# A change to a kernel

A Trainium2 kernel in raw Bass. Each change is traced through the code before it is run; then its result is given, and at the end why.

## The inputs

From the reference program:

~~~python
D_MODEL = 1024
BATCH = 1
SEQ = 512
DEPTH = 4
N_MIXERS = 3
EXPAND = 2
D_INNER = EXPAND * D_MODEL
POOL_WINDOWS = (2, 4, 8, 16)
N_POOL_GROUPS = len(POOL_WINDOWS)
POOL_GROUP = D_INNER // N_POOL_GROUPS
CONV_WIDTH = 3
N_HEADS = 16
QK_NOPE_DIM = 128
QK_ROPE_DIM = 64
V_HEAD_DIM = D_INNER // N_HEADS
Q_LORA_RANK = 384
KV_LORA_RANK = 256
MLA_IN_DIM = Q_LORA_RANK + KV_LORA_RANK + QK_ROPE_DIM + D_INNER
ATTN_SCALE = (QK_NOPE_DIM + QK_ROPE_DIM) ** -0.5
ROPE_BASE = 10000.0
Q_BLOCK = 128
NORM_EPS = 1e-6
MAX_POS_OFFSET = 1024
N_POOL = (DEPTH + 2) // 3
N_CONV = (DEPTH + 1) // 3
N_MLA = DEPTH // 3
DEPTH_2 = 2
CHUNK = 64
EPS = 1e-6
ROPE_THETA = 10000.0
SB_HEAD_DIM = 64
SB_WIDTH = D_MODEL // 2
SB_HEADS = SB_WIDTH // SB_HEAD_DIM
DF_HEAD_DIM = 64
DF_WIDTH = D_MODEL - SB_WIDTH
DF_HEADS = DF_WIDTH // (2 * DF_HEAD_DIM)
MIX_WIDTH = SB_WIDTH + DF_WIDTH
PROJ_WIDTH = 3 * SB_WIDTH + 3 * DF_WIDTH
D_FF = 4 * D_MODEL
_drawn_inputs = setup_inputs
def setup_inputs(seed=0):
    out = dict(first_inputs(seed))
    for name, value in second_inputs(seed + 1).items():
        if name != "x":
            out[name + "_2"] = value
    return out
def setup_inputs(seed=0):
    import zlib
    import numpy as np
    out = dict(_drawn_inputs(seed))
    spreads = {}
    factors = {'pool_scale': 3.173,
     'mla_norm': 8.0,
     'mla_q_norm': 8.0,
     'mla_kv_norm': 8.0,
     'attn_norm_2': 4.046,
     'subln_norm_2': 7.638,
     'lam_q2_2': 8.0,
     'mlp_norm_2': 3.677,
     'final_norm_2': 2.827}
    for name, (base, spread) in spreads.items():
        noise = np.random.default_rng([zlib.crc32(name.encode()), seed]).standard_normal(out[name].shape)
        drawn = base * np.exp(spread * noise) if base else spread * noise
        out[name] = __import__('jax').numpy.asarray(drawn.astype(out[name].dtype))
    for name, factor in factors.items():
        out[name] = (out[name] * factor).astype(out[name].dtype)
    return out
~~~

## The kernel

This version passes the check below. Parts that the changes do not touch are left out, as marked.

~~~python
import itertools
import math
from contextlib import ExitStack
import numpy as np
import concourse.bass as bass
from concourse import mybir
F32 = mybir.dt.float32
F32R = mybir.dt.float32r
I32 = mybir.dt.int32
ALU = mybir.AluOpType
ACT = mybir.ActivationFunctionType
AXX = mybir.AxisListType.X
S = 512
NT = 8
WN = 1024
NRAW = 4
NSPLIT = 3
# ... lines 18 to 38 left out
C_ID, C_ONE, C_CAUS, C_CHUNK, C_INV, C_CNT, C_SGN, C_EPS = (
# ... lines 40 to 44 left out
GR = (((2, 3), 896, 384), ((1,), 512, 384), ((0,), 0, 512))
# ... lines 46 to 53 left out
    ('wo', 0, 1), ('wo', 0, 2), ('wo', 0, 3), ('wo', 1, 0), ('wo', 1, 1), ('wo', 1, 2), ('wo', 1, 3))
LAYER_BANKS = (
    0, 1, 2, 3, 4, 0, 1, 2, 3, 1, 0, 4, 2, 3, 0, 1, 4, 2, 3, 0, 1, 2, 4, 3, 0, 0, 3, 4, 1, 2, 0, 1, 2, 3, 4, 0, 1,
# ... lines 57 to 62 stand in the diff
class Quiet:
    def said(self, *a, **k):
        return self
# ... lines 66 to 70 left out
        self.do = handle
        self.sems = sems
        self.past = {}
    def wait_ge(self, name, value):
        if value > self.past.get(name, 0):
            self.past[name] = value
            self.do.wait_ge(self.sems[name], value)
class Counts:
# ... lines 79 to 83 left out
    def mark(self, name, *results, by=1):
        self.total[name] += by
        for r in results:
            assert r not in self.value or r[0] in ("accfree", "wfree", "stored", "dup"), r
            self.value[r] = (name, self.total[name])
        return self.sems[name], by
    def at(self, *result):
        if self.known is None:
            return "act", 0
        return self.known[result]
def unit_table(D):
    units, index, lows = [], {}, False
    def add(key, src, ncol, dup=False):
# ... lines 97 to 99 left out
    def low(on):
        flips.append((len(units), on))
# ... lines 102 to 172 left out
        for at, now in flips:
# ... lines 174 to 179 left out
    def add(key, i=None):
# ... lines 181 to 244 left out
def program(nc, D, out):
    ctx = ExitStack()
    with ctx:
# ... lines 248 to 252 left out
        YH = [sb(f"yh{i}", S, F32R) for i in range(8)]
        YL = [sb(f"yl{i}", S, F32R) for i in range(8)]
        G = [sb(f"g{i}", S, F32R) for i in range(20)]
        SETS = [[sb(f"s1{i}", 1280), sb(f"s2{i}", 1280), sb(f"pth{i}", 1280, F32R), sb(f"ptl{i}", 1280, F32R)]
                for i in range(2)]
        S1, S2, PTH, PTL = SETS[0]
        raw = [sb(f"raw{i}", WN) for i in range(NRAW)]
        WH = [sb(f"wh{i}", WN, F32R) for i in range(NSPLIT)]
        WL = [sb(f"wl{i}", WN, F32R) for i in range(NSPLIT)]
        TF = [sb(f"t{i}", S + PAD) for i in range(4)]
        R = sb("r", S)
        OB = sb("ob", S)
        ACC = sb("acc", S)
# ... lines 266 to 269 left out
        onesr = sb("onesr", 128, F32R)
        trir = sb("trir", 128, F32R)
# ... lines 272 to 280 left out
        ident = const[:, C_ID:C_ID + 128]
        ones = const[:, C_ONE:C_ONE + 128]
        m_caus = const[:, C_CAUS:C_CAUS + 128]
        m_chunk = const[:, C_CHUNK:C_CHUNK + 128]
        m_before, m_after = OB[:, 0:128], OB[:, 128:256]
# ... lines 286 to 290 left out
        def temp(*key):
            n = temps[key][0]
            return TF[n][:, PAD:PAD + S]
        def shifted(key, d):
            return TF[temps[key][0]][:, PAD - d:PAD + S - d]
        place = {}
        def ps(*key):
            return PS[place.get(key, 0)]
# ... lines 299 to 301 left out
        def sqk(p):
            q0, ql_, k0, k1 = (YH[2], YL[2], YH[3], YL[3]) if p == 1 else G[8:12]
            return (q0, (YL[1], YH[1], YH[2], YH[3])[p]), ql_, (k0, k1)
# ... lines 305 to 308 left out
        SA, SL, SBH, SBL = SETS[0]
        GA, GB, DFH, DFL = SETS[1]
# ... lines 311 to 314 left out
        QF = (X1[:, 0:S], X1[:, S:2 * S], X2[:, 0:S])
        Z3 = (S2[:, 0:S], S2[:, S:2 * S], X2[:, S:2 * S])
        KVF = (S1[:, 0:S], S1[:, S:2 * S])
        PROB = (S1, X1)
        CD, CR2 = X1[:, 0:S], X1[:, S:2 * S]
        POS, TURNS = X2[:, 0:S], X2[:, S:2 * S]
        vh, vl = SETS[1][2], SETS[1][3]
        PZ = (S1[:, 0:S], S1[:, S:2 * S], S2[:, 0:S], S2[:, S:2 * S])
        CV = (S1[:, 0:S], S1[:, S:2 * S])
        CB = (S2[:, 0:S], S2[:, S:2 * S])
        R1 = SETS[1][0][:, 0:S]
        XT = [(b[:, 0:S], b[:, S:2 * S]) for b in (SL, GA, GB)] + [(COS[:, :], SIN[:, :])]
# ... lines 327 to 332 stand in the diff
            return ("acc", use, {"kv": 1, "q": 2}.get(use, 7 if isinstance(use, int) else 0))
        NORMS = ("pool_norm0", "conv_norm", "mla_norm", "pool_norm1", "attn_norm0", "mlp_norm0", "attn_norm1",
                 "mlp_norm1")
        def pe_program(handle, c):
# ... lines 337 to 339 left out
            def use(i, key):
                if ring[1][i] is not None:
                    pe.wait_ge(*at("psfree", *ring[1][i]))
# ... lines 343 to 355 left out
                return pe.do.matmul(o, ll, rh_, start=False, stop=stop)
            def gemm8(key, h, l, ready=None, norm=None):
                n = unit[key]
# ... lines 359 to 365 stand in the diff
                    cc = slice(k * 128, k * 128 + 128)
                    mm = mm3(b[:, :], wh[:, cc], wl[:, cc], h[k][:, :], l[k][:, :], k == 0, k == 7)
                mm.then_inc(*mark("group", ("mm",) + key, ("wfree", n)))
            def xgemm(st, *key, first=False, norm=None):
                gemm8(key, XH, XL, (lambda k: ("xl", st, k)) if first else None, norm)
            def out_proj(name, rb, first=0):
                for m in range(first, 8):
# ... lines 373 to 378 stand in the diff
                    *mark("group", ("mm", "rs", use), ("accfree", use)))
            def row_squares(use, src=None):
                b = bank("rr", use)
                src = ACC if src is None else src
                for i in range(4):
                    mm = pe.do.matmul(b[:, i:i + 1], src[:, i * 128:i * 128 + 128], ones[:, 0:1], start=True, stop=True)
                mm.then_inc(*mark("group", ("mm", "rr", use), ("accfree", use)))
            def first_pair(st, keys, rows):
# ... lines 387 to 395 left out
                for key, n, (wh, wl), b in zip(keys, ns, ws, bs):
# ... lines 397 to 400 left out
                    mm.then_inc(*mark("group", ("mm",) + key, ("wfree", n)))
            def opening():
# ... lines 403 to 425 left out
                for k in range(8):
                    pe.wait_ge(*at("xl", 0, k))
                    for u in range(2):
                        mm = part(u, k, WH[u], XL, stop=k == 7)
                        if k == 7:
                            mm.then_inc(*mark("group", ("mm",) + keys[u], ("wfree", u)))
            def pool_layer(j, st):
                for g in range(4):
                    if j == 0 and g == 0:
# ... lines 435 to 441 stand in the diff
                        n = unit["grp", j, g, i2]
                        wh, wl = unit_ready(n)
                        for ii in range(2):
# ... lines 445 to 451 left out
                            mm.then_inc(*mark("group", ("mm", "grp", j, g, 2 * i2 + ii), ("wfree", n)))
                    if g % 2:
                        out_proj(f"po{j}", g // 2)
            def conv_layer():
# ... lines 456 to 464 stand in the diff
                        out_proj("co", i2 // 4)
            def turn_probs(src, key):
                for kbs, k0, n in TP:
                    b = bank("tp", *key, kbs[0])
                    at0 = 0
                    for kb in kbs:
                        for qb in range(kb, 4):
                            mm = pe.do.transpose(b[:, at0:at0 + 128],
                                                 src[:, OFF[qb] + kb * 128:OFF[qb] + kb * 128 + 128], ident)
                            at0 += 128
                    mm.then_inc(*mark("group", ("mm", "tp") + key + (kbs[0],)))
            def weigh_v(key, col, PH, PL, VH, VL):
# ... lines 477 to 480 left out
                mm.then_inc(*mark("group", ("mm", "pv") + key))
            def mla_layer():
                def q_up(key, n, cols):
# ... lines 484 to 488 left out
                    mm.then_inc(*mark("group", ("mm",) + key, ("wfree", n)))
                def k_up(h, n, c0):
# ... lines 491 to 495 left out
                    mm.then_inc(*mark("group", ("mm", "kn", h), ("wfree", n)))
# ... lines 497 to 503 left out
                def v_pair(h, halves=range(2)):
                    n = unit["vk", h]
                    wh, wl = unit_ready(n)
                    for half in halves:
# ... lines 508 to 514 left out
                        mm.then_inc(*mark("group", ("mm", "vv", h, half), ("wfree", n)))
# ... lines 516 to 525 left out
                def scores(h):
# ... lines 527 to 534 left out
                    rope(b01[:, 128:384], h, 1).then_inc(*mark("group", ("mm", "sc", h, 16)))
                    rope(b2[:, 0:384], h, 2).then_inc(*mark("group", ("mm", "sc", h, 32)))
                    rope(b3[:, :], h, 3).then_inc(*mark("group", ("mm", "sc", h, 34)))
# ... lines 538 to 543 left out
                def out_part(m, ks):
# ... lines 545 to 551 left out
                    if ks[-1] == 7:
                        mm.then_inc(*mark("group", ("mm", "mo", 1, m), ("wfree", n)))
# ... lines 554 to 609 left out
            def second_layer(l):
                st = 4 + 2 * l
                def v_part(which, part, half):
                    n = unit["v", l, which, part, half]
                    wh, wl = unit_ready(n)
                    for tb in range(4):
# ... lines 616 to 629 left out
                        if done:
                            mm.then_inc(*mark("group", *done))
                def norms():
# ... lines 633 to 635 left out
                    if l == 0:
                        b = bank("rs", "ob")
                        pe.wait_ge(*at("obsq", 7))
                        pe.do.matmul(b[:, :], ones, OB[:, :], start=True, stop=True).then_inc(
# ... lines 640 to 644 left out
                def sb_scores(h):
# ... lines 646 to 651 left out
                    pe.wait_ge(*at("ones"))
# ... lines 653 to 660 left out
                        b = ps("ss", l, h, kbs[0])
# ... lines 662 to 667 left out
                def sb_between(h):
                    for n, (kbs, k0, width) in enumerate(GR):
# ... lines 670 to 680 left out
                        mm.then_inc(*mark("group", ("mm", "sb", l, h, kbs[0])))
                def sb_pv(h):
# ... lines 683 to 690 left out
                    mm.then_inc(*mark("group", ("mm", "pv", l, "s", h)))
                def df_scores(h, base):
# ... lines 693 to 695 left out
                    for qb in DF_QBS[base]:
# ... lines 697 to 699 left out
                        lo, hi = slice(0, 64), slice(64, 128)
# ... lines 701 to 706 left out
                    mm.then_inc(*mark("group", ("mm", "ds", l, h, base)))
# ... lines 708 to 718 left out
                def wo(half, m, parts=(0, 1, 2, 3)):
# ... lines 720 to 727 left out
                    if parts[-1] == 3:
                        mm.then_inc(*mark("group", ("mm", "wo", l, half, m), ("wfree", n)))
# ... lines 730 to 765 left out
            def turn_x(tb, half):
# ... lines 767 to 771 left out
                mm.then_inc(*mark("group", ("mm", "ox", tb, half)))
            def last_product():
                for half in range(2):
                    bs = [bank("ft", half, tb) for tb in range(4)]
                    for kps in ((0,), (1,), (2, 3)) if half else ((0,), (1,), (2,), (3,)):
# ... lines 777 to 781 left out
                        for i, tb in steps:
# ... lines 783 to 788 left out
                            if k == 7:
                                done = [("mm", "ft", half, tb)] + ([("wfree", n) for n in ns] if tb == 3 else [])
                                mm.then_inc(*mark("group", *done))
                        if kps[-1] < 3:
                            mm.then_inc(*mark("group", ("wfree", ns[0])))
# ... lines 794 to 806 left out
        def own_temp(e, at, *key):
            before = temps[key][1]
            if before is not None:
# ... lines 810 to 812 left out
        def act_program(handle, c):
# ... lines 814 to 816 left out
            def weights(n):
                while made[0] <= min(n, len(units) - 1):
# ... lines 819 to 824 left out
                    if dup:
                        hv = h[:, 0:2 * ncol].rearrange("p (k d c) -> p k d c", d=2, c=64)
                        rv = r[:, 0:ncol].rearrange("p (k c) -> p k c", c=64)
                        act.do.activation(hv[:, :, 0, :], rv, ACT.Copy)
                        act.do.activation(hv[:, :, 1, :], rv, ACT.Copy).then_inc(*mark("whi", ("whi", k)))
                    else:
                        act.do.activation(h[:, 0:ncol], r[:, 0:ncol], ACT.Copy).then_inc(*mark("whi", ("whi", k)))
# ... lines 832 to 834 left out
            def high(dst, src, need, done, scale=None):
                act.wait_ge(*at(*need))
                if scale is None:
                    act.do.activation(dst, src, ACT.Copy).then_inc(*mark("act", done))
                else:
                    act.do.activation(dst, src, ACT.Copy, scale=scale).then_inc(*mark("act", done))
            def square(use, k, src, need):
                act.wait_ge(*at(*need))
                if k == 0:
                    if acc_before(use):
                        act.wait_ge(*at(*acc_before(use)))
                    act.do.activation(ACC[:, :], src, ACT.Square).then_inc(*mark("act", ("acc", use, 0)))
                else:
                    t = own_temp(act, at, "sq", use, k)
# ... lines 849 to 854 stand in the diff
                    act.do.activation(t, b[:, :], ACT.Ln, scale=1.0 / n).then_inc(
                        *mark("act", ("root", use), ("psfree", "rs", use)))
                else:
                    act.do.activation(t, b[:, :], ACT.Sqrt, bias=eps, scale=1.0 / n).then_inc(
                        *mark("act", ("root", use), ("psfree", "rs", use)))
                if log:
                    dst = own_temp(act, at, "rs", *use[1:])
# ... lines 862 to 864 left out
            def root_rows(use, col):
                b = ps("rr", use)
                act.wait_ge(*at("mm", "rr", use))
                act.do.activation(small[:, col + 4:col + 8], b[:, 0:4], ACT.Sqrt, bias=eps, scale=1.0 / 1024).then_inc(
                    *mark("act", ("rootr", use), ("psfree", "rr", use)))
            def x_high(st, m):
                high(XH[m][:, :], x[m][:, :], ("x", st, m), ("xh", st, m), vcol(NORMS[st], m))
# ... lines 872 to 875 left out
            def load():
                act.do.preload_act_table_set("sqrt_and_others")
                act.wait_ge(*at("vec"))
                for m in range(8):
                    act.wait_ge(*at("xin", m))
                    act.do.activation(XH[m][:, :], x[m][:, :], ACT.Copy, scale=vcol("pool_norm0", m)).then_inc(
# ... lines 882 to 892 left out
            def y_high(name, rb, k, src, need, rows=slice(0, 128), done=None):
                if rb:
                    act.wait_ge(*at("mm", name, rb - 1, 7))
                high(YH[k][rows, :], src, need, done or ("yh", name, rb, k))
# ... lines 897 to 923 left out
            def conv_layer(done):
                for i2 in range(8):
                    for i in (2 * i2, 2 * i2 + 1):
# ... lines 927 to 930 left out
                        act.wait_ge(*at("ch", i))
                        if i > 1:
                            act.wait_ge(*at("cb", i - 2))
                        act.do.activation(CV[i % 2], temp("ch", i), ACT.Copy, scale=vcol("conv_w2", i)).then_inc(
# ... lines 935 to 964 left out
            def mla_layer(done):
# ... lines 966 to 968 left out
                def rope_high(h):
# ... lines 970 to 974 left out
                    act.do.activation(RQ[1][64:128, :], t[64:128, :], ACT.Copy).then_inc(*mark("act", ("rqh", h)))
# ... lines 976 to 1084 left out
            def between(m):
                square(4, m, x[m][:, :], ("x", "mid", m))
                act.wait_ge(*at(*(("acc", 4, 0) if m == 0 else ("sqt", 4, m))))
                act.do.activation(x[m][:, :], x[m][:, :], ACT.Copy, scale=vcol("final_norm", m)).then_inc(
# ... lines 1089 to 1096 left out
            def second_layer(l, done):
# ... lines 1098 to 1123 left out
                def plain(nm, p):
                    qs, _, ks = sqk(p)
                    t = temp("pj", l, nm, p)
                    if p > 1:
                        act.wait_ge(*at("mm", "ss", l, 3 if p == 2 else 5, 0))
                    if nm == "sk":
                        high(ks[0][0:64, :], t[0:64, :], ("pj", l, nm, p), ("plhx", l, p))
                        high(ks[1][64:128, :], t[64:128, :], ("pj", l, nm, p), ("plh", l, nm, p))
# ... lines 1132 to 1134 left out
                    high(qs[1][:, :], t, ("pj", l, nm, p), ("plh", l, nm, p))
# ... lines 1136 to 1146 left out
                    swap(l, nm, h, ps(nm, l, h), ("mm", nm, l, h))
                def rot(nm, h):
                    if h == 2:
                        act.wait_ge(*at("mm", "ss", l, 3, 0) if nm == "dq" else at("mm", "ds", l, 0, 16))
                    if h == 3:
                        act.wait_ge(*at("mm", "ds", l, 1, 16))
                    high(dqk(h)[0 if nm == "dq" else 1][0][:, :], temp("t1", l, nm, h), ("t1", l, nm, h),
                         ("t1h", l, nm, h))
                def soft(h):
                    if h:
                        act.wait_ge(*at("bpl", l, h - 1, 0))
                    for kbs, k0, n in GR:
                        act.wait_ge(*at("mm", "ss", l, h, kbs[0]))
                        act.do.activation(SA[:, k0:k0 + n], ps("ss", l, h, kbs[0])[:, 0:n], ACT.Abs).then_inc(
                            *mark("act", ("abs", l, h, kbs[0])))
                    for kbs, k0, n in GR:
                        act.wait_ge(*at("abs", l, h, kbs[0]))
                        act.do.activation(SA[:, k0:k0 + n], SA[:, k0:k0 + n], ACT.Exp, scale=-1.0).then_inc(
                            *mark("act", ("sexp", l, h, kbs[0])))
                    for kbs, k0, n in GR:
# ... lines 1167 to 1172 stand in the diff
                    for kbs, k0, n in GR:
                        high(SBH[:, k0:k0 + n], SA[:, k0:k0 + n], ("kept", l, h, kbs[0]), ("kph", l, h, kbs[0]))
                def weights_of(h):
                    act.wait_ge(*at("mm", "sb", l, h, 0))
                    for kbs, k0, n in GR:
                        act.wait_ge(*at("logw", l, h, kbs[0]))
                        act.do.activation(SA[:, k0:k0 + n], SA[:, k0:k0 + n], ACT.Exp).then_inc(
                            *mark("act", ("wexp", l, h, kbs[0])))
                        high(SBH[:, k0:k0 + n], SA[:, k0:k0 + n], ("wexp", l, h, kbs[0]), ("bph", l, h, kbs[0]))
                def sb_tail(h):
# ... lines 1183 to 1185 left out
                    high(YL[p][64 * e:64 * e + 64, :], ps("pv", l, "s", h)[64:128, :], ("mm", "pv", l, "s", h),
                         ("pvtail", l, h))
                def sb_out(h):
                    p, e = h // 2, h % 2
                    rr = slice(64 * e, 64 * e + 64)
                    high(YH[p][rr, :], ps("pv", l, "s", h)[0:64, :], ("pvsum", l, h), ("yh", "wo", l, p, e))
                def df_exp(h, base):
# ... lines 1193 to 1202 left out
                    free = [("psfree", "ds", l, h, qb, m) for qb in qbs if qb != 1 for m in range(2)]
                    exps(blocks, base, 0.125, ("neg", l, h, base)).then_inc(*mark("act", ("exp", l, h, base), *free))
                def df_turn(h):
                    turn_high(DFH, (l, h), None, ("mm", "pv", l, "d", h - 1) if h else None)
                def df_out(h):
# ... lines 1208 to 1212 left out
                    act.do.activation(OB[:, :], ps("pv", l, "d", h)[:, :], ACT.Copy).then_inc(
                        *mark("act", ("oc", l, h), ("psfree", "pv", l, "d", h)))
# ... lines 1215 to 1217 left out
                def df_high(h):
                    if h in (1, 2):
                        act.wait_ge(*at("mm", "ds", l, h + 1, 16))
                    high(YH[4 + h][:, :], OB[:, :], ("on", l, h), ("yh", "wo", l, 4 + h))
# ... lines 1222 to 1230 left out
                plain("sq", 0)
                taking('v', l, 0, 1, 0)
# ... lines 1233 to 1238 stand in the diff
                turned("dq", 0)
                v_high(0, 1)
# ... lines 1241 to 1244 left out
                taking('sq', l, 1)
                rot("dk", 0)
# ... lines 1247 to 1252 stand in the diff
                sb_tail(0)
                turned("dk", 1)
# ... lines 1255 to 1262 left out
                turned("dk", 2)
                taking('dq', l, 1)
# ... lines 1265 to 1270 stand in the diff
                rot("dk", 2)
                v_high(1, 1)
# ... lines 1273 to 1277 left out
                df_exp(1, 34)
                v_high(1, 0)
                taking('dq', l, 2)
# ... lines 1281 to 1286 stand in the diff
                turned("dq", 2)
                df_root(0)
                turned("dq", 3)
# ... lines 1290 to 1300 left out
                df_turn(1)
                df_exp(2, 34)
                double(2)
# ... lines 1304 to 1309 stand in the diff
                df_root(1)
                keep(4)
                sb_tail(3)
# ... lines 1313 to 1317 left out
                df_high(1)
                weights_of(4)
                df_out(2)
# ... lines 1321 to 1326 stand in the diff
                taking('wo', l, 0, 0)
                plain("sk", 3)
                sb_out(4)
                df_exp(3, 16)
                double(3)
                weights_of(5)
                df_root(2)
# ... lines 1334 to 1339 stand in the diff
                df_out(3)
                sb_out(5)
                taking('wo', l, 0, 3)
                taking('wo', l, 0, 2)
# ... lines 1344 to 1349 stand in the diff
                taking('wo', l, 1, 0)
                sb_out(6)
                weights_of(7)
# ... lines 1353 to 1375 left out
                for qd in range(4):
                    for i in range(8):
# ... lines 1378 to 1383 left out
                        if l == 1 and qd == 3:
                            act.wait_ge(*at("mm", "ox", i // 2, i % 2))
                            act.do.activation(XT[i // 2][i % 2], ps("ox", i // 2, i % 2)[:, :], ACT.Copy).then_inc(
                                *mark("act", ("xt", i // 2, i % 2), ("psfree", "ox", i // 2, i % 2)))
# ... lines 1388 to 1396 left out
            for half in range(2):
                for kp in range(4):
                    taking("f2t", half, kp)
                for tb in range(4):
# ... lines 1401 to 1403 left out
                    if half:
# ... lines 1405 to 1410 left out
                        act.do.activation(o, o, ACT.Copy, scale=sc(28, tb)).then_inc(*mark("act", ("o", tb, 0)))
        def dve_program(handle, c):
# ... lines 1413 to 1415 left out
            def mine():
                return "dve", c.total["dve"]
            def weights(n):
                while made[0] <= min(n, len(units) - 1):
# ... lines 1420 to 1425 left out
                    r, h, lo = raw[k % NRAW], WH[k % NSPLIT], WL[k % NSPLIT]
                    if dup:
                        hv = h[:, 0:2 * ncol].rearrange("p (k d c) -> p k d c", d=2, c=64)
                        lv = lo[:, 0:2 * ncol].rearrange("p (k d c) -> p k d c", d=2, c=64)
                        rv = r[:, 0:ncol].rearrange("p (k c) -> p k c", c=64)
                        dve.do.tensor_tensor(lv[:, :, 0, :], rv, f(hv[:, :, 0, :]), ALU.subtract)
                        dve.do.tensor_tensor(lv[:, :, 1, :], rv, f(hv[:, :, 1, :]), ALU.subtract).then_inc(
                            *mark("wlo", ("wlo", k)))
                    else:
                        dve.do.tensor_tensor(lo[:, 0:ncol], r[:, 0:ncol], f(h[:, 0:ncol]), ALU.subtract).then_inc(
# ... lines 1436 to 1438 left out
            def low(dst, src, h, need, *done):
                dve.wait_ge(*at(*need))
                dve.do.tensor_tensor(dst, src, f(h), ALU.subtract).then_inc(*mark("dve", *done))
            def low_scaled(dst, src, h, scale, need, *done):
# ... lines 1443 to 1448 stand in the diff
            def recip_rows(use, *done):
                dve.wait_ge(*at("rootr", use))
                dve.do.reciprocal(small[:, 0:4], small[:, 4:8]).then_inc(*mark("dve", *done))
            def scaled(dst, st, key, *done):
                dve.wait_ge(*at("mm", *key))
                dve.wait_ge(*at("rstd", st))
                dve.do.tensor_tensor(dst, ps(*key)[:, :], R[:, :], ALU.mult).then_inc(
                    *mark("dve", ("psfree",) + key, *done))
            def x_low(st, m):
                low_scaled(XL[m][:, :], x[m][:, :], XH[m][:, :], vcol(NORMS[st], m), ("xh", st, m), ("xl", st, m))
            def add_out(m, key, *done):
                dve.wait_ge(*at("mm", *key))
                dve.do.tensor_tensor(x[m][:, :], ps(*key)[:, :], x[m][:, :], ALU.add).then_inc(
                    *mark("dve", ("psfree",) + key, *done))
            def out_proj(name, rb, st=None, first=0):
                for m in range(first, 8):
                    taking(name, rb, m)
                    add_out(m, (name, rb, m), ("x", name, rb, m) if st is None else ("x", st, m))
                    if st is not None and st != "mid" and st < 8:
# ... lines 1468 to 1471 left out
            def load():
# ... lines 1473 to 1476 left out
                    if m == 1:
                        weights(1)
                weights(2)
# ... lines 1480 to 1486 stand in the diff
                sc_name = f"pool_scale{j}"
                for g in range(4):
                    w = 2 ** (g + 1)
                    for i in range(4):
# ... lines 1491 to 1500 left out
                        for d in range(g + 1):
                            dst = (names[d % 2],) + key
                            o = own_temp(dve, at, *dst)
                            dve.wait_ge(*mine())
# ... lines 1505 to 1510 left out
                        dve.wait_ge(*mine())
                        dve.do.scalar_tensor_tensor(other, s, 1.0 / w, U, ALU.mult, ALU.subtract).then_inc(*mark("dve"))
                        dve.wait_ge(*mine())
                        dve.do.tensor_tensor(other[:, 0:w], s[:, 0:w], const[:, C_CNT + 16 * g:C_CNT + 16 * g + w],
                                             ALU.mult).then_inc(*mark("dve"))
                        dve.wait_ge(*mine())
                        dve.do.tensor_tensor(other[:, 0:w], other[:, 0:w], U[:, 0:w], ALU.subtract).then_inc(
                            *mark("dve", ("pooled",) + key, ("tfree", "U") + key))
                        k = (g % 2) * 8 + i
                        low(G[k + 4][:, :], other, G[k][:, :], ("gh",) + key, ("gl",) + key, ("tfree", "B1") + key,
# ... lines 1521 to 1540 left out
            def conv_layer():
                for i2 in range(8):
                    for i in (2 * i2, 2 * i2 + 1):
                        taking("cc", i)
                        if i == 0:
                            recip_root(1, R[:, :])
                            dve.wait_ge(*mine())
# ... lines 1548 to 1554 left out
                        dve.wait_ge(*at("mm", "ch", i))
                        dve.wait_ge(*at("psfree", "cc", i))
                        dve.do.tensor_tensor(t, ps("ch", i)[:, :], CD, ALU.mult).then_inc(
# ... lines 1558 to 1560 left out
                        dve.do.scalar_tensor_tensor(a, shifted(("ch", i), 1), vcol("conv_w1", i), a, ALU.mult,
                                                    ALU.add).then_inc(*mark("dve"))
                        dve.wait_ge(*mine())
                        dve.do.scalar_tensor_tensor(a, shifted(("ch", i), 2), vcol("conv_w0", i), a, ALU.mult,
                                                    ALU.add).then_inc(*mark("dve", ("cv0", i), ("tfree", "ch", i)))
# ... lines 1566 to 1595 left out
            def maxima(blocks, needs, mask, scale, base, done):
# ... lines 1597 to 1605 left out
                dve.wait_ge(*mine())
                dve.do.tensor_scalar(sc(base, 4, k), sc(base, 0, k), -scale, None, ALU.mult).then_inc(
                    *mark("dve", ("neg",) + done))
            def positions():
                dve.wait_ge(*at("pos"))
                dve.do.tensor_copy(OB[:, :], POS.bitcast(I32)).then_inc(*mark("dve"))
                dve.wait_ge(*mine())
                dve.do.tensor_scalar(OB[:, :], OB[:, :], const[:, C_INV:C_INV + 1], None, ALU.mult).then_inc(*mark("dve"))
            def angle(nm, r, turn, back):
                dve.wait_ge(*mine())
                dve.do.tensor_scalar(TURNS, OB[:, :], 1.0 / TWO_PI, turn, ALU.mult, ALU.add).then_inc(*mark("dve"))
                dve.wait_ge(*mine())
                dve.do.tensor_scalar(TURNS, TURNS, MAGIC, None, ALU.add).then_inc(*mark("dve"))
                dve.wait_ge(*mine())
                dve.do.tensor_scalar(TURNS, TURNS, MAGIC, None, ALU.subtract).then_inc(*mark("dve"))
                for src, step in ((OB[:, :], C1), (r, C2), (r, C3)):
                    dve.wait_ge(*mine())
                    dve.do.scalar_tensor_tensor(r, TURNS, -step, src, ALU.mult, ALU.add).then_inc(*mark("dve"))
                if back:
                    dve.wait_ge(*mine())
                    dve.do.tensor_scalar(r, r, back, None, ALU.add).then_inc(*mark("dve"))
                dve.wait_ge(*mine())
                dve.do.tensor_scalar(r, r, PI_LO, -PI_LO, ALU.min, ALU.max).then_inc(*mark("dve", ("angle", nm)))
            def mla_layer():
# ... lines 1630 to 1642 left out
                def rope_low(h):
# ... lines 1644 to 1646 left out
                    dve.do.tensor_tensor(RQ[1][0:64, :], t[64:128, :], f(RQ[1][64:128, :]), ALU.subtract).then_inc(
# ... lines 1648 to 1775 left out
            def second_layer(l):
                st = 4 + 2 * l
                def scalars():
# ... lines 1779 to 1783 left out
                    dve.wait_ge(*mine())
# ... lines 1785 to 1787 left out
                    dve.do.scalar_tensor_tensor(LAM, small[:, 59:60], linit(l), small[:, 58:59], ALU.subtract,
                                                ALU.subtract).then_inc(*mark("dve"))
                    dve.do.tensor_scalar(GS, vcol(f"subln{l}", 0), 1.0 - linit(l), None, ALU.mult).then_inc(
                        *mark("dve", ("lamgs", l)))
                def norms():
# ... lines 1793 to 1799 left out
                    for n, o, r, key in ((0, t, R1, ("rs", "ob")), (1, small[:, 4:8], small[:, 0:4], ("rr", "ob"))):
                        dve.wait_ge(*at("mm", *key))
                        dve.wait_ge(*mine())
                        dve.do.tensor_tensor(o, ps(*key)[:, 0:4 if n else S], r, ALU.mult).then_inc(
                            *mark("dve", ("psfree",) + key))
                        dve.wait_ge(*mine())
                        dve.do.tensor_tensor(o, o, r, ALU.mult).then_inc(*mark("dve", ("both", n)))
                def both_norms():
# ... lines 1808 to 1810 left out
                    for n, o, r, dst, done in (
# ... lines 1812 to 1815 left out
                        dve.wait_ge(*mine())
# ... lines 1817 to 1821 left out
                def v_low(which, part):
                    for tb in range(4):
# ... lines 1824 to 1829 left out
                        low_scaled(dst, src, h, small[:, tb:tb + 1], ("vsh", l, which, part, tb | 1),
                                   ("vsl", l, which, part, tb),
                                   *([("psfree", "v", l, which, part, tb // 2)] if tb % 2 else []))
                def project(nm, k):
                    t = own_temp(dve, at, "pj", l, nm, k)
                    dve.wait_ge(*at("rstdr")) if l == 0 else dve.wait_ge(*at("rstd", st))
                    if nm == "sq":
                        dve.wait_ge(*at("mm", nm, l, k))
                        dve.do.scalar_tensor_tensor(t, ps(nm, l, k)[:, :], 0.125, R[:, :], ALU.mult, ALU.mult).then_inc(
                            *mark("dve", ("psfree", nm, l, k), ("pj", l, nm, k)))
                    else:
                        scaled(t, st, (nm, l, k), ("pj", l, nm, k))
                def plain(nm, k):
                    qs, q_l, ks = sqk(k)
                    t = temp("pj", l, nm, k)
                    if nm == "sk":
                        low(ks[0][64:128, :], t[0:64, :], ks[0][0:64, :], ("plhx", l, k), ("plx", l, k))
                        low(ks[1][0:64, :], t[64:128, :], ks[1][64:128, :], ("plh", l, nm, k), ("pl", l, nm, k),
                            ("tfree", "pj", l, nm, k))
                    else:
                        low(q_l[:, :], t, qs[1][:, :], ("plh", l, nm, k), ("pl", l, nm, k), ("tfree", "pj", l, nm, k))
                def turned(nm, h):
                    turn_cos((l, nm, h), ps(nm, l, h)[:, :], (("cosr", l), ("mm", nm, l, h), ("sw", l, nm, h)),
                             ("psfree", nm, l, h))
                def rot(nm, h):
                    dh, dl = dqk(h)[0 if nm == "dq" else 1]
                    low(dl[:, :], temp("t1", l, nm, h), dh[:, :], ("t1h", l, nm, h), ("t1split", l, nm, h),
                        ("tfree", "t1", l, nm, h))
                def soft(h):
                    for kbs, k0, n in GR:
# ... lines 1860 to 1870 stand in the diff
                            ("kpl", l, h, kbs[0]))
# ... lines 1872 to 1877 stand in the diff
                def weights_of(h):
                    for kbs, k0, n in GR:
                        low(SBL[:, k0:k0 + n], SA[:, k0:k0 + n], SBH[:, k0:k0 + n], ("bph", l, h, kbs[0]),
# ... lines 1881 to 1887 left out
                def sb_out(h):
                    p, e = h // 2, h % 2
                    rr = slice(64 * e, 64 * e + 64)
                    low(YL[p][rr, :], ps("pv", l, "s", h)[0:64, :], YH[p][rr, :], ("yh", "wo", l, p, e),
                        ("yl", "wo", l, p) if e else ("ylx", l, p), ("psfree", "pv", l, "s", h))
# ... lines 1893 to 1936 left out
                def df_norm(h):
                    dve.wait_ge(*at("rstd", ("df", l, h)))
                    dve.wait_ge(*at("lamgs", l))
                    dve.do.scalar_tensor_tensor(OB[:, :], OB[:, :], GS, temp("rs", l, h), ALU.mult, ALU.mult).then_inc(
# ... lines 1941 to 2117 left out
            def last_rows(half, tb):
# ... lines 2119 to 2124 left out
                if half == 0:
                    dve.wait_ge(*at("fn"))
                    dve.wait_ge(*mine())
# ... lines 2128 to 2131 left out
                dve.wait_ge(*mine())
# ... lines 2133 to 2151 left out
        def pool_program(handle, c):
# ... lines 2153 to 2155 left out
            def mine():
                return "pool", c.total["pool"]
            def weights(n):
                while made[0] <= min(n, len(units) - 1):
# ... lines 2160 to 2165 left out
                    r, h, lo = raw[k % NRAW], WH[k % NSPLIT], WL[k % NSPLIT]
                    if dup:
# ... lines 2168 to 2171 left out
                        pool.do.tensor_tensor(lv[:, :, 1, :], rv, f(hv[:, :, 1, :]), ALU.subtract).then_inc(
                            *mark("wlop", ("wlo", k)))
                    else:
                        pool.do.tensor_tensor(lo[:, 0:ncol], r[:, 0:ncol], f(h[:, 0:ncol]), ALU.subtract).then_inc(
# ... lines 2176 to 2178 left out
            def add_square(use, k):
                pool.wait_ge(*at("sqt", use, k))
                pool.wait_ge(*at("acc", use, k - 1))
                pool.do.tensor_tensor(ACC[:, :], ACC[:, :], temp("sq", use, k), ALU.add).then_inc(
# ... lines 2183 to 2188 left out
            def turn(key, *done):
# ... lines 2190 to 2192 left out
                pool.wait_ge(*mine())
# ... lines 2194 to 2544 left out
~~~

## The check

Each version is built for the chip and then run in the instruction-level simulator with its race detector on. The run must end, and the outputs must be finite and agree with the reference within bounds. A version can fail by a data race, a semaphore race, a deadlock, NaN or inf, wrong values, a read of memory that it has not written, or a refusal by the build. The simulator fills memory that was never written with NaN and refuses most reads of bytes that still belong to an earlier tile. The race detector takes semaphore waits and drains, with what follows from them, as order. Queue order serves between TensorE's matmuls and transposes, except in the row-tile case below; on another engine it does not order a compute instruction's write after an earlier compute instruction's read, whatever the distance. It also counts as data races, when nothing orders them, two engines on one PSUM bank and 32-partition quadrant, reads included; two matmuls from different row tiles of one tiling mode into one bank and quadrant; and two Pool instructions in which different Q7 cores both read or both write the same 16 partitions, the cores being counted from each operand's start partition. A wait on an engine's compute instruction covers its earlier compute instructions. Most reads of SBUF or PSUM bytes last written under another tensor's name are refused, padding included.

## Change 1, to the kernel above

~~~diff
--- before.py
+++ after.py
@@ -57,6 +57,8 @@
     2, 3, 4, 1, 0, 2, 3, 4, 1, 1, 3, 4, 0, 2, 1, 3, 0, 4, 2, 3, 1, 4, 1, 2, 3, 0, 4, 1, 2, 4, 0, 3, 1, 2, 4, 0, 3,
     2, 1, 0, 2, 3, 4, 1, 0, 0, 2, 3, 4, 5, 6, 7, 1, 3, 7, 2, 4)
 LAST_BANKS = (0, 6, 5, 1, 3, 7, 2, 4)
+SUMS_SPLIT = (1, 2, 3, 5, 7)
+NORM_AT = 5
 LAST_ROWS = (1, 0, 4, 2, 3, 5, 7, 6)
 SEMS = ("xin0", "xin1", "xin2", "xin3", "xin4", "xin5", "xin6", "xin7", "consts", "vec", "raw0", "raw1", "raw2", "raw3", "pos", "lam", "cos", "sin", "fn", "out",
         "group", "dupa", "dupb", "whi", "wlo", "wlop", "act", "dve", "pool")
@@ -327,6 +329,8 @@
         LAM, GS = small[:, 60:61], small[:, 61:62]
         def linit(l):
             return 0.8 - 0.6 * math.exp(-0.3 * l)
+        def sum_parts(use):
+            return (PTH[:, 0:S], PTL[:, 0:S]) if use == 2 else (DFH[:, 0:S], DFL[:, 0:S])
         def last_square(use):
             if isinstance(use, tuple):
                 return ("accd", *use[1:])
@@ -359,7 +363,7 @@
                 wh, wl = unit_ready(n)
                 b = bank(*key)
                 for k in range(8):
-                    if norm is not None and k == 2:
+                    if norm is not None and k == (NORM_AT if norm in SUMS_SPLIT else 4):
                         sum_squares(norm)
                     if ready is not None:
                         pe.wait_ge(*at(*ready(k)))
@@ -373,6 +377,14 @@
                     gemm8((name, rb, m), YH, YL, (lambda k: ("yl", name, rb, k)) if m == first else None)
             def sum_squares(use):
                 b = bank("rs", use)
+                if use in SUMS_SPLIT:
+                    pe.wait_ge(*at("ones"))
+                    pe.wait_ge(*at("suml", use))
+                    h, lo = sum_parts(use)
+                    pe.do.matmul(b[:, :], onesr[:, :], h, start=True, stop=False)
+                    pe.do.matmul(b[:, :], onesr[:, :], lo, start=False, stop=True).then_inc(
+                        *mark("group", ("mm", "rs", use)))
+                    return
                 pe.wait_ge(*at(*last_square(use)))
                 pe.wait_ge(*at("const"))
                 pe.do.matmul(b[:, :], ones, ACC[:, :], start=True, stop=True).then_inc(
@@ -435,7 +447,7 @@
                         opening()
                     for i in range(2 if j == 0 and g == 0 else 0, 4):
                         xgemm(st, "u", j, g, i, first=g == 0 and i == 0,
-                              norm=st if g == 0 and i == (1 if j else 3) else None)
+                              norm=st if g == 0 and i == 3 else None)
                     for i in range(4):
                         xgemm(st, "z", j, g, i)
                     for i2 in range(2):
@@ -456,9 +468,7 @@
                 for i2 in range(8):
                     for i in (2 * i2, 2 * i2 + 1):
                         xgemm(1, "cc", i, first=i == 0)
-                        if i == 0:
-                            sum_squares(1)
-                        xgemm(1, "ch", i)
+                        xgemm(1, "ch", i, norm=1 if i == 0 else None)
                         xgemm(1, "cb", i)
                         xgemm(1, "cz", i)
                     if i2 % 4 == 3:
@@ -849,6 +859,8 @@
                     act.do.activation(t, src, ACT.Square).then_inc(*mark("act", ("sqt", use, k)))
             def root(use, n, log=False):
                 b = ps("rs", use)
+                if use in SUMS_SPLIT:
+                    high(sum_parts(use)[0], ACC[:, :], last_square(use), ("sumh", use))
                 t = own_temp(act, at, *rt_key(use))
                 act.wait_ge(*at("mm", "rs", use))
                 if log:
@@ -1167,6 +1179,10 @@
                         act.wait_ge(*at("sexp", l, h, kbs[0]))
                         act.do.activation(SA[:, k0:k0 + n], SA[:, k0:k0 + n], ACT.Ln, bias=1.0).then_inc(
                             *mark("act", ("soft", l, h, kbs[0])))
+                def copies(h):
+                    for kbs, k0, n in GR:
+                        act.do.activation(SL[:, k0:k0 + n], ps("ss", l, h, kbs[0])[:, 0:n], ACT.Copy).then_inc(
+                            *mark("act", ("copied", l, h, kbs[0]), ("psfree", "ss", l, h, kbs[0])))
                 def keep(h):
                     if h:
                         act.wait_ge(*at("mm", "pv", l, "s", h - 1))
@@ -1233,6 +1249,7 @@
                 plain("sk", 0)
                 taking('dq', l, 0)
                 soft(0)
+                copies(0)
                 double(0)
                 keep(0)
                 taking('v', l, 0, 1, 1)
@@ -1247,6 +1264,7 @@
                 taking('dk', l, 1)
                 plain("sq", 1)
                 soft(1)
+                copies(1)
                 df_exp(0, 34)
                 keep(1)
                 double(1)
@@ -1265,6 +1283,7 @@
                 turned("dq", 1)
                 taking('v', l, 1, 1, 0)
                 soft(2)
+                copies(2)
                 taking('v', l, 1, 1, 1)
                 df_turn(0)
                 rot("dq", 1)
@@ -1281,6 +1300,7 @@
                 weights_of(2)
                 df_out(0)
                 soft(3)
+                copies(3)
                 df_exp(1, 32)
                 df_exp(1, 16)
                 taking('dq', l, 3)
@@ -1304,6 +1324,7 @@
                 weights_of(3)
                 df_out(1)
                 soft(4)
+                copies(4)
                 df_exp(2, 32)
                 df_exp(2, 16)
                 turned("dk", 3)
@@ -1321,6 +1342,7 @@
                 df_exp(3, 34)
                 plain("sq", 3)
                 soft(5)
+                copies(5)
                 df_exp(3, 32)
                 keep(5)
                 sb_tail(4)
@@ -1334,6 +1356,7 @@
                 taking('wo', l, 0, 1)
                 df_turn(3)
                 soft(6)
+                copies(6)
                 df_high(2)
                 keep(6)
                 sb_tail(5)
@@ -1344,6 +1367,7 @@
                 weights_of(6)
                 df_root(3)
                 soft(7)
+                copies(7)
                 df_high(3)
                 keep(7)
                 sb_tail(6)
@@ -1443,6 +1467,9 @@
                 dve.wait_ge(*at(*need))
                 dve.do.scalar_tensor_tensor(dst, src, scale, f(h), ALU.mult, ALU.subtract).then_inc(*mark("dve", *done))
             def recip_root(use, dst):
+                if use in SUMS_SPLIT:
+                    h, lo = sum_parts(use)
+                    low(lo, ACC[:, :], h, ("sumh", use), ("suml", use), ("accfree", use))
                 dve.wait_ge(*at("root", use))
                 dve.do.reciprocal(dst, temp(*rt_key(use))).then_inc(
                     *mark("dve", ("rstd", use), ("tfree",) + rt_key(use)))
@@ -1480,7 +1507,7 @@
                 dve.wait_ge(*at("const"))
                 dve.do.tensor_copy(identr[:, :], ident)
                 dve.do.tensor_copy(onesr[:, :], ones)
-                dve.do.tensor_copy(trir[:, :], m_after)
+                dve.do.tensor_tensor(trir[:, :], m_after, ident, ALU.add)
                 dve.do.tensor_scalar(hidden[:, :], m_before, 1.0, -NEG, ALU.subtract, ALU.mult).then_inc(
                     *mark("dve", ("ones",)))
             def pool_layer(j, st, out_st):
@@ -1860,11 +1887,8 @@
                         a = SA[:, k0:k0 + n]
                         src = ps("ss", l, h, kbs[0])[:, 0:n]
                         dve.wait_ge(*at("soft", l, h, kbs[0]))
-                        dve.do.scalar_tensor_tensor(SL[:, k0:k0 + n], src, 0.0, a, ALU.min, ALU.subtract).then_inc(
-                            *mark("dve"))
-                        dve.wait_ge(*mine())
                         dve.do.scalar_tensor_tensor(a, src, 0.0, a, ALU.max, ALU.add).then_inc(
-                            *mark("dve", ("kept", l, h, kbs[0]), ("psfree", "ss", l, h, kbs[0])))
+                            *mark("dve", ("kept", l, h, kbs[0])))
                 def keep(h):
                     for kbs, k0, n in GR:
                         low(SBL[:, k0:k0 + n], SA[:, k0:k0 + n], SBH[:, k0:k0 + n], ("kph", l, h, kbs[0]),
@@ -1872,6 +1896,7 @@
                 def between(h):
                     for kbs, k0, n in GR:
                         dve.wait_ge(*at("mm", "sb", l, h, kbs[0]))
+                        dve.wait_ge(*at("copied", l, h, kbs[0]))
                         dve.do.tensor_tensor(SA[:, k0:k0 + n], SL[:, k0:k0 + n], ps("sb", l, h, kbs[0])[:, 0:n],
                                              ALU.subtract).then_inc(
                             *mark("dve", ("logw", l, h, kbs[0]), ("psfree", "sb", l, h, kbs[0])))
~~~

### Trace

1. Hunks in order.
- Constants `SUMS_SPLIT = (1, 2, 3, 5, 7)`, `NORM_AT = 5`.
- `sum_parts(use)`: columns 0:512 of PTH/PTL for use 2, of DFH/DFL otherwise (F32R).
- `gemm8`: `sum_squares` moves from k == 2 to k == 5 (split uses) or k == 4.
- `sum_squares`: for split uses, two `onesr` matmuls into bank ("rs", use), waiting on "ones" and "suml"; "accfree" is no longer marked here.
- Pool layer: norm at i == 3 for both j. Conv layer: norm moves into gemm ("ch", 0).
- ACT `root`: writes the high part of ACC, marks "sumh".
- ACT `copies(h)`: copies PSUM ("ss", l, h, kb) into SL, marks "copied" and "psfree"; called right after each `soft(h)`.
- DVE `recip_root`: writes the low part, marks "suml", "accfree".
- `trir` becomes `m_after + ident`.
- DVE `soft`: the SL write, one `mine()` wait and the "psfree" mark go.
- DVE `between`: new wait on "copied".

2. Who touches bank ("ss", l, h, kb)? PE writes it and marks ("mm","ss",...). ACT reads it in `soft` with `ACT.Abs`. DVE reads it as `src` in `scalar_tensor_tensor(a, src, 0.0, a, ALU.max, ALU.add)` after `dve.wait_ge(*at("soft", l, h, kbs[0]))`. Before the change ACT's only read was the Abs, earlier on the ACT queue than the Ln that marks "soft", so DVE's wait covered it. Now ACT reads the bank again in `copies`, after the Ln.

3. Semaphore values for l = 0, h = 0, with "act" at N before `soft(0)`. GR order is kb 2, 1, 0, widths 384, 384, 512.
- Abs: N+1, N+2, N+3. Exp: N+4 to N+6.
- Ln: ("soft",0,0,2) = N+7, ("soft",0,0,1) = N+8, ("soft",0,0,0) = N+9.
- Copies: ("copied",0,0,2) = N+10, then N+11, N+12.
DVE's read for kb 2 waits on act >= N+7, for kb 1 on N+8, for kb 0 on N+9. Each is below the copy of the same bank, so the DVE read is not ordered after the copy.

4. Is the copy ordered after the DVE read instead? `copies` contains no `wait_ge`. The last ACT waits before it are on ("sexp", ...), ACT's own counter. The waits on ("kept", ...) sit in ACT `keep`, which is called after `copies(0)` and `double(0)`. A wait on a DVE mark later than "kept" cannot precede `soft(h)`, because "kept" itself needs "soft". So ACT reading `ps("ss",0,0,2)[:, 0:384]` and DVE reading the same `[:, 0:384]` are unordered, on all four quadrants. The Trainium skill, page "PSUM — Partial Sum Buffer", states that two engines on one bank and quadrant collide, a ScalarE read against a VectorE read included, and warns that readers then get wrong data; the check counts this pair as a data race.

5. Could an earlier DVE wait raise the threshold to N+10 or more? The head of DVE `soft` is printed across the diff context: slices, then the "soft" wait only. The DVE call order is left out. A preceding DVE call that waits on a mark of an ACT compute instruction issued after `copies(h)` would close it for that head. ACT's next marks come from `double(0)` and `keep(0)`, and `keep(0)` needs "kept" from this very DVE read. For h = 4 `df_exp(2, 32)`, `df_exp(2, 16)`, `turned` lie between; for h = 5 only `df_exp(3, 32)`; for h = 6 `df_high(2)`; for h = 7 `df_high(3)`. The printed lines supply no such wait, and the pair recurs 8 heads × 3 groups × 2 layers = 48 times.

6. "psfree" for the ss bank now comes from the ACT copy. PE's `use` waits `at("psfree", *ring[1][i])`, meaning act >= N+10 for kb 2. Does that cover DVE's read? It does not: the increment depends on ACT alone. The next PE writer of that bank is ordered behind DVE only if it also waits on "kept" or "kpl" of head h; the bank sequence is left out. A second race, PE write against DVE read, is possible and comes later than step 4.

7. SL write by the copy for head h against DVE's read of SL in `between(h-1)`. ACT `soft(h)` begins with `act.wait_ge(*at("bpl", l, h - 1, 0))`. "bpl" follows "bph", "wexp" and "logw", and "logw" is marked by the `between` instruction reading SL. A wait covers DVE's earlier instructions, so this is ordered. The read in `between(h)` has its new "copied" wait. For h = 0, SL is S2, used in the MLA layer as Z3; the copy follows ("mm","ss",l,0), which depends on the layer's x through PE and DVE.

8. Values of logw. Let sp(s) = max(s,0) + ln(1+e^-|s|), the "kept" value. Before: SL = min(s,0) − ln(1+e^-|s|) = s − sp(s), minus the strict sum from `trir`. After: SL = s, and `ident` adds the diagonal term sp(s) to the sum. Both give s − sp(s) − the strict sum, provided the mask `hidden` enters through the scores; those PE lines are left out. With a masked score near NEG, sp is 0 and the exponential is 0.

9. The `trir` instruction reads OB and const, both SBUF from partition 0, and writes F32R as the old copy did, values 0 and 1. `dve.wait_ge(*at("const"))` precedes it, and the "ones" mark on the next instruction covers it for PE.

10. Split sum chain: ACT `high` waits `last_square(use)` and marks "sumh"; DVE `low` waits "sumh" and marks "suml"; PE waits "suml" at k == 5; ACT then waits ("mm","rs"). Deadlock could come from ACT or DVE waiting, before these calls, on a gemm PE has not finished, or from a weight split that PE needs before `sum_squares` standing behind these calls. For use 1 DVE runs `taking("cc", 0)` and then `recip_root(1)`, and PE completes ("cc",0) without either; PE fetched the ("ch",0) weights in `unit_ready(n)` before k == 5, which needs ACT and DVE to have split that unit ahead of `root`/`recip_root`. The look-ahead of `taking` is left out, so a hang is possible but not shown. `sum_squares` takes a different bank from the open gemm, and its start=True clears only that bank.

11. ACC and the sum buffers. "accfree" from DVE `low` follows "sumh", so both ACC readers finish before the next `square(use, 0)`. Overwriting DFH/DFL at uses 5 and 7 follows the layer's output projection through the x waits. For use 2, PTH/PTL are read by the rs matmuls before "rstd", and later MLA writers depend on "rstd". Uses 1 and 3 touch DFH/DFL, whose MLA reads precede the out projection. No buffer is added, so space is unchanged.

12. Weighing. The sum chain of step 10 runs earlier, but no printed line shows a cycle. The ACT and DVE reads of one ss bank in steps 3 to 5 are unordered on every schedule by the printed lines, first at l = 0, h = 0, kb 2. The early "psfree" of step 6 ranks behind it. The version is expected to fail with a PSUM data race.

Verdict before the run: it fails with a data race (chance of passing: 5 in 100).

### Result

The version failed with a data race.

~~~text
PsumBankConflict: PSUM bank conflict (core 0): DVE READ(ps1) and the earlier Activation READ(ps1) both use PSUM bank 1, partitions 0-31, and nothing orders them: the earlier instruction is Activation instruction #801 and engine DVE is only synchronized with Activation instructions through #798.
Prior Instruction I-3607 : ACT Activation out=[dt.float32@s20_set+896:[[1280, 128], [1, 384]]] in=[dt.float32@ps1_set:[[512, 128], [1, 384]], 0, 1, 0] func=ActivationFunctionType.Copy  update:S[s_act]++1
Current Instruction I-8101 : DVE TensorScalarPtr wait:S[s_act]>=474 out=[dt.float32@s10_set+896:[[1280, 128], [1, 384]]] in=[dt.float32@ps1_set:[[512, 128], [1, 384]], 0, dt.float32@s10_set+896:[[1280, 128], [1, 384]]] op0=AluOpType.max reverse0=False op1=AluOpType.add reverse1=False apply_transpose=False is_tensor_scalar_addr=False is_scalar_tensor_tensor=True is_tensor_tensor_scan=False negate_second_output=False  update:S[s_dve]++1
~~~

## Trying a fix

Steps 3 to 5 found it: DVE's `max` read of ps1 waits on act 474, the Ln (Activation #798); the kb 2 copy, #801, also reads ps1. DVE must wait for "copied" and itself mark "psfree", curing step 6; ACT waiting on "kept" would risk a cycle.

~~~diff
--- before.py
+++ after.py
@@ -1183,5 +1183,5 @@
                     for kbs, k0, n in GR:
                         act.do.activation(SL[:, k0:k0 + n], ps("ss", l, h, kbs[0])[:, 0:n], ACT.Copy).then_inc(
-                            *mark("act", ("copied", l, h, kbs[0]), ("psfree", "ss", l, h, kbs[0])))
+                            *mark("act", ("copied", l, h, kbs[0])))
                 def keep(h):
                     if h:
@@ -1887,7 +1887,7 @@
                         a = SA[:, k0:k0 + n]
                         src = ps("ss", l, h, kbs[0])[:, 0:n]
-                        dve.wait_ge(*at("soft", l, h, kbs[0]))
+                        dve.wait_ge(*at("copied", l, h, kbs[0]))
                         dve.do.scalar_tensor_tensor(a, src, 0.0, a, ALU.max, ALU.add).then_inc(
-                            *mark("dve", ("kept", l, h, kbs[0])))
+                            *mark("dve", ("kept", l, h, kbs[0]), ("psfree", "ss", l, h, kbs[0])))
                 def keep(h):
                     for kbs, k0, n in GR:
~~~

For kb 2 of the first head the DVE wait rises from 474 to 477, which covers the copy and the earlier Ln. "psfree" then follows both readers. `copies` holds no wait and comes straight after the Ln instructions, so the new wait adds no cycle. No increment or buffer is added. What remains is a fault hidden until now, in the split sums or in left-out users of SL; a pass is the likelier outcome. Chance of passing: 83 in 100.

The patched version passed the check.

The run confirms that the patch cures the reported race: the two reads are now really ordered, and "psfree" follows both. It was not run on a chip. DVE's reads for groups 2 and 1 now also wait for the Lns of the groups after them, and the bank's release goes back to DVE. Issuing the copies before the Ln loop, with DVE waiting on "soft" again, would avoid that wait. That ACT waiting on "kept" would risk a cycle rests on the left-out DVE call order; no run tested it.

## Why change 1 failed

The rule stands in the check and in the Trainium skill, page "PSUM — Partial Sum Buffer": two engines on one bank and quadrant collide, reads included. That page reports an error status and wrong read data on trn2, so on a chip the kernel could end in that error with wrong values whenever the reads overlap (not run). Before the change the printed ACT read, `ACT.Abs`, preceded the Ln marking "soft", so DVE's wait covered it.

The trace in hindsight. The trace's forecast was right, and steps 3 and 4 decided it: the gap of three they give between "soft" and "copied" holds, for the `kbs[0]` = 2 group predicted; the message prints no `l` or `h`. Steps 5, 6 and 11 are inexact. Step 5's list for h = 4 omits `df_root(1)`, which also stands before `keep(4)`. Step 6's "only if" is too narrow: a wait on any later DVE mark would also order the PE writer behind DVE's read. Step 11's reason holds for use 3 only: use 1 is `conv_norm`, which comes before the MLA layer, so the MLA reads of DFH/DFL follow it. Step 5's doubt about a stronger DVE wait is settled for the reported pair: DVE was synchronized only through the Ln. The patched version moves the early "psfree" of step 6 back to DVE; its race was not shown, and no run tested that hunk alone. That version keeps the split sums and the new `trir`, so in the simulator it settles the hang doubt of step 10 and the values of step 8. Steps 5 to 11 leaned on left-out lines.

To carry over. When a change adds a read of a PSUM bank and quadrant that another engine also reads, compare its place in that engine's queue with the mark the other reader waits on: a read issued after that mark is unordered unless another wait orders it, and reads by two engines also collide. Check that the mark freeing the bank covers both readers.
